# A change to a kernel

A Trainium2 kernel in Tile. Each change is traced through the code before it is run; then its result is given, and at the end why.

## The reference

~~~python
import jax, jax.numpy as jnp
from jax import lax
import numpy as np
D_MODEL = 1024
BATCH = 1
SEQ = 2048
DEPTH = 2
N_MIXERS = 2
PLE_DIM = 256
EPS = 1e-6
NEG_BIG = -1e30
A_HEADS = 16
A_KV_HEADS = 4
A_GROUP = A_HEADS // A_KV_HEADS
A_HEAD_DIM = D_MODEL // A_HEADS
A_WIDTH = A_HEADS * A_HEAD_DIM
A_KV_WIDTH = A_KV_HEADS * A_HEAD_DIM
A_IN = A_WIDTH + 2 * A_KV_WIDTH + A_WIDTH
WINDOW = 128
BLOCK = 128
B_HEADS = 16
B_NOPE = 64
B_ROPE = 32
B_VDIM = 64
B_WIDTH = B_HEADS * B_VDIM
Q_LORA = 384
KV_LORA = 256
B_IN = Q_LORA + KV_LORA + B_ROPE + B_WIDTH
ROPE_THETA = 10000.0
Q_BLOCK = 128
N_A = (DEPTH + 1) // 2
N_B = DEPTH // 2
kernel_name = "hybrid_swa_sink_alibi_mla_encoder"
def rms_norm(x, g):
    xf = x.astype(jnp.float32)
    y = xf * lax.rsqrt(jnp.mean(xf * xf, axis=-1, keepdims=True) + EPS)
    return (y * g.astype(jnp.float32)).astype(x.dtype)
def alibi_slopes(n):
    return 2.0 ** (-8.0 * jnp.arange(1, n + 1, dtype=jnp.float32) / n)
def rotate(x, cos, sin):
    half = x.shape[-1] // 2
    x1, x2 = x[..., :half], x[..., half:]
    return jnp.concatenate([x1 * cos - x2 * sin, x1 * sin + x2 * cos], axis=-1)
def windowed_gqa(u, w_in, sink, w_out):
    B_, S, _ = u.shape
    nb = S // BLOCK
    proj = u @ w_in
    q, k, v, z = jnp.split(proj, [A_WIDTH, A_WIDTH + A_KV_WIDTH, A_WIDTH + 2 * A_KV_WIDTH], axis=-1)
    q = q.reshape(B_, nb, BLOCK, A_KV_HEADS, A_GROUP, A_HEAD_DIM).swapaxes(0, 1)
    k = k.reshape(B_, S, A_KV_HEADS, A_HEAD_DIM)
    v = v.reshape(B_, S, A_KV_HEADS, A_HEAD_DIM)
    pad = ((0, 0), (BLOCK, BLOCK), (0, 0), (0, 0))
    kp = jnp.pad(k, pad)
    vp = jnp.pad(v, pad)
    scale = A_HEAD_DIM ** -0.5
    slopes = alibi_slopes(A_HEADS).reshape(A_KV_HEADS, A_GROUP)
    sink_l = sink.astype(jnp.float32).reshape(A_KV_HEADS, A_GROUP)
    qi = jnp.arange(BLOCK)
    kj = jnp.arange(3 * BLOCK)
    rel = (kj[None, :] - BLOCK) - qi[:, None]
    dist = jnp.abs(rel).astype(jnp.float32)
    in_window = jnp.abs(rel) <= WINDOW
    def block_fn(args):
        q_blk, b = args
        start = b * BLOCK
        k_blk = lax.dynamic_slice_in_dim(kp, start, 3 * BLOCK, axis=1)
        v_blk = lax.dynamic_slice_in_dim(vp, start, 3 * BLOCK, axis=1)
        s_pos = start - BLOCK + kj
        valid = in_window & ((s_pos >= 0) & (s_pos < S))[None, :]
        logits = jnp.einsum('bqkgd,bskd->bkgqs', q_blk, k_blk).astype(jnp.float32) * scale
        logits = logits - slopes[:, :, None, None] * dist
        logits = jnp.where(valid, logits, NEG_BIG)
        sink_col = jnp.broadcast_to(sink_l[None, :, :, None, None], logits.shape[:-1] + (1,))
        probs = jax.nn.softmax(jnp.concatenate([logits, sink_col], axis=-1), axis=-1)[..., :-1]
        return jnp.einsum('bkgqs,bskd->bqkgd', probs.astype(v_blk.dtype), v_blk)
    o = lax.map(block_fn, (q, jnp.arange(nb)))
    o = o.swapaxes(0, 1).reshape(B_, S, A_WIDTH)
    return (o * jax.nn.silu(z)) @ w_out
def mla(u, w_in, q_norm, w_qb, kv_norm, w_kvb, w_out):
    B_, S, _ = u.shape
    nb = S // Q_BLOCK
    proj = u @ w_in
    cq, ckv, k_rope, z = jnp.split(proj, [Q_LORA, Q_LORA + KV_LORA, Q_LORA + KV_LORA + B_ROPE], axis=-1)
    q = (rms_norm(cq, q_norm) @ w_qb).reshape(B_, S, B_HEADS, B_NOPE + B_ROPE)
    q_nope, q_rope = q[..., :B_NOPE], q[..., B_NOPE:]
    kv = (rms_norm(ckv, kv_norm) @ w_kvb).reshape(B_, S, B_HEADS, B_NOPE + B_VDIM)
    k_nope, v = kv[..., :B_NOPE], kv[..., B_NOPE:]
    half = B_ROPE // 2
    inv_freq = ROPE_THETA ** (-jnp.arange(half, dtype=jnp.float32) / half)
    ang = jnp.arange(S, dtype=jnp.float32)[:, None] * inv_freq[None, :]
    cos, sin = jnp.cos(ang).astype(u.dtype), jnp.sin(ang).astype(u.dtype)
    q_rope = rotate(q_rope, cos[:, None, :], sin[:, None, :])
    k_rope = rotate(k_rope, cos, sin)
    scale = (B_NOPE + B_ROPE) ** -0.5
    qn = q_nope.reshape(B_, nb, Q_BLOCK, B_HEADS, B_NOPE).swapaxes(0, 1)
    qr = q_rope.reshape(B_, nb, Q_BLOCK, B_HEADS, B_ROPE).swapaxes(0, 1)
    def block_fn(args):
        qn_b, qr_b = args
        logits = (jnp.einsum('bqhd,bshd->bhqs', qn_b, k_nope)
                  + jnp.einsum('bqhr,bsr->bhqs', qr_b, k_rope)).astype(jnp.float32) * scale
        probs = jax.nn.softmax(logits, axis=-1)
        return jnp.einsum('bhqs,bshd->bqhd', probs.astype(v.dtype), v)
    o = lax.map(block_fn, (qn, qr)).swapaxes(0, 1).reshape(B_, S, B_WIDTH)
    return (o * jax.nn.silu(z)) @ w_out
def setup_inputs(seed: int = 0) -> dict:
    key = jax.random.key(seed)
    ks = jax.random.split(key, 18)
    f32 = jnp.float32
    nrm = lambda k, shape, s: jax.random.normal(k, shape, f32) * s
    gain = lambda k, shape: 1.0 + 0.05 * jax.random.normal(k, shape, f32)
    return {
        "x": jax.random.normal(ks[0], (BATCH, SEQ, D_MODEL), f32),
        "p": jax.random.normal(ks[1], (DEPTH, BATCH, SEQ, PLE_DIM), f32),
        "norm_g": gain(ks[2], (DEPTH, D_MODEL)),
        "a_w_in": nrm(ks[3], (N_A, D_MODEL, A_IN), D_MODEL ** -0.5),
        "a_sink": nrm(ks[4], (N_A, A_HEADS), 1.0),
        "a_w_out": nrm(ks[5], (N_A, A_WIDTH, D_MODEL), A_WIDTH ** -0.5),
        "b_w_in": nrm(ks[6], (N_B, D_MODEL, B_IN), D_MODEL ** -0.5),
        "b_q_norm": gain(ks[7], (N_B, Q_LORA)),
        "b_w_qb": nrm(ks[8], (N_B, Q_LORA, B_HEADS * (B_NOPE + B_ROPE)), Q_LORA ** -0.5),
        "b_kv_norm": gain(ks[9], (N_B, KV_LORA)),
        "b_w_kvb": nrm(ks[10], (N_B, KV_LORA, B_HEADS * (B_NOPE + B_VDIM)), KV_LORA ** -0.5),
        "b_w_out": nrm(ks[11], (N_B, B_WIDTH, D_MODEL), B_WIDTH ** -0.5),
        "ple_w": nrm(ks[12], (DEPTH, PLE_DIM, D_MODEL), PLE_DIM ** -0.5),
        "ple_norm_g": gain(ks[13], (DEPTH, D_MODEL)),
        "ple_w_gate": nrm(ks[14], (DEPTH, D_MODEL, D_MODEL), D_MODEL ** -0.5),
        "final_norm_g": gain(ks[15], (D_MODEL,)),
    }
def reference(x, p, norm_g, a_w_in, a_sink, a_w_out, b_w_in, b_q_norm, b_w_qb,
              b_kv_norm, b_w_kvb, b_w_out, ple_w, ple_norm_g, ple_w_gate, final_norm_g):
    h = x
    for i in range(DEPTH):
        u = rms_norm(h, norm_g[i])
        j = i // N_MIXERS
        if i % N_MIXERS == 0:
            y = windowed_gqa(u, a_w_in[j], a_sink[j], a_w_out[j])
        else:
            y = mla(u, b_w_in[j], b_q_norm[j], b_w_qb[j], b_kv_norm[j], b_w_kvb[j], b_w_out[j])
        h = h + y
        gate = jax.nn.sigmoid(rms_norm(h, ple_norm_g[i]) @ ple_w_gate[i])
        h = h + (p[i] @ ple_w[i]) * gate
    return rms_norm(h, final_norm_g)
_drawn_inputs = setup_inputs
def setup_inputs(seed=0):
    import zlib
    import numpy as np
    out = dict(_drawn_inputs(seed))
    spreads = {}
    factors = {'norm_g': 4.738, 'a_sink': 46.208, 'b_q_norm': 8.0, 'b_kv_norm': 8.0, 'ple_norm_g': 14.226}
    for name, (base, spread) in spreads.items():
        noise = np.random.default_rng([zlib.crc32(name.encode()), seed]).standard_normal(out[name].shape)
        drawn = base * np.exp(spread * noise) if base else spread * noise
        out[name] = __import__('jax').numpy.asarray(drawn.astype(out[name].dtype))
    for name, factor in factors.items():
        out[name] = (out[name] * factor).astype(out[name].dtype)
    return out
~~~

## The kernel

This version passes the check below. Parts that the changes do not touch are left out, as marked.

~~~python
import math
import concourse.bass as bass
import concourse.tile as tile
from concourse import mybir
from concourse._compat import with_exitstack
F32 = mybir.dt.float32
F32R = mybir.dt.float32r
AF = mybir.ActivationFunctionType
ALU = mybir.AluOpType
AX = mybir.AxisListType
ET = mybir.EngineType
ENGINES = {ET.PE, ET.Activation, ET.DVE, ET.Pool}
PSUM = bass.MemoryType.PSUM
DRAM = bass.MemoryType.DRAM
P = 128
D = 1024
T = 2048
NT = T // P
NC8 = D // P
TG = 512
NG = T // TG
HEADS = 16
EPS = 1e-6
W3 = 384
SCALE_A = 64 ** -0.5
SCALE_B = 96 ** -0.5
BLOCKS = {"R": (128, F32R), "X": (16, F32R), "Y": (16, F32R), "F": (47, F32)}
MAXAT, EXPAT, EXPBY, DENAT_A, TURNAT, TURNBY, PARTAT, MIXAT, FINAT = 0.1, 4.5, 0.75, 0.5, 8.7, 1.33, 0.1, 3, 2
# ... lines 29 to 46 stand in the diff
    return ap.bitcast(F32)
class Ring:
    def __init__(self, k, *spots):
        self.k, self.spots, self.n = k, spots, 0
    def tile(self, shape, dtype=F32):
        self.n += 1
        return self.k.at(self.spots[(self.n - 1) % len(self.spots)], shape, dtype)
class Banks:
    def __init__(self, k, lo, hi):
        self.k, self.lo, self.hi, self.n = k, lo, hi, lo
    def next(self):
        b = self.n
        self.n = self.lo + (b + 1 - self.lo) % (self.hi - self.lo)
        return self.k.ps[:, b, :]
class Small:
    def __init__(self, k, lo, hi):
        self.k, self.at, self.hi, self.rings = k, lo, hi, {}
    def tile(self, key, n=1):
        if key not in self.rings:
            self.rings[key] = Ring(self.k, *(("F", self.at + i * n / 256) for i in range(4)))
            self.at += n / 64
            assert self.at <= self.hi
        return self.rings[key].tile([P, n])
# ... lines 70 to 72 left out
    def add(self, t, f, *args):
        self.steps.append((t, f, args))
# ... lines 75 to 78 left out
class K:
    def __init__(self, nc, tc, a, ctx):
        self.nc, self.tc, self.a = nc, tc, a
        self.pool = ctx.enter_context(tc.tile_pool(name="sb", bufs=1, reuse_waits="tile"))
        self.ident = self.pool.tile([P, P], F32, name="ident")
        self.blocks = {}
        for n, (kb, dt) in BLOCKS.items():
# ... lines 86 to 90 left out
        dr = ctx.enter_context(tc.tile_pool(name="scratch", bufs=1, space=DRAM))
# ... lines 92 to 98 left out
        self.ple = [mk("ple0", [T, D]), mk("ple1", [T, D])]
# ... lines 100 to 106 left out
        self.b_o = mk("b_o", [D, T])
        self.a_rden = mk("a_rden", [HEADS, T])
        self.b_den = mk("b_den", [HEADS, T])
# ... lines 110 to 112 left out
    def at(self, spot, shape, dtype=F32):
        n, kb = spot
        lo, size = int(kb * 256), math.prod(shape[1:])
        assert lo + size <= BLOCKS[n][0] * 256, spot
        b = self.blocks[n]
        v = b[0 : shape[0], lo : lo + size]
        if dtype != b.dtype:
            v = v.bitcast(dtype)
        if len(shape) > 2:
            d = " ".join(f"d{i}" for i in range(len(shape) - 1))
            v = v.rearrange(f"p ({d}) -> p {d}", **{f"d{i}": s for i, s in enumerate(shape[1:])})
        return v
    def ring(self, *spots):
        return Ring(self, *spots)
    def fring(self, *kbs):
        return Ring(self, *(("F", kb) for kb in kbs))
# ... lines 129 to 139 left out
    def rstd(self, src, n, junk, key):
# ... lines 141 to 147 left out
        nc.vector.reciprocal(r, r)
# ... lines 149 to 158 left out
    def transposed(self, psp, src, hi, lo):
        nc = self.nc
        for half in range(2):
            tp = psp.next()
            for i in range(4):
                c = 4 * half + i
                nc.tensor.transpose(tp[:, i * P : (i + 1) * P], src[:, c * P : (c + 1) * P], self.ident)
            s = slice(4 * half, 4 * half + 4)
# ... lines 167 to 172 left out
            mm(out, lhsT=lh, rhs=rl, start=False, stop=False)
            mm(out, lhsT=ll, rhs=rh, start=False, stop=(last and i == n - 1))
    def bcast_load(self, dst, row):
        self.nc.sync.dma_start(dst, row.unsqueeze(0).broadcast_to([P, row.shape[0]]))
# ... lines 177 to 183 stand in the diff
    ul = [k.at(("R", 32 * i + 16), [P, NC8, TG], F32R) for i in range(NG)]
    w_in = a["a_w_in"][0]
    def tiles(tg):
        for i in range(4):
            xt = xts.tile([P, D])
            nc.sync.dma_start(xt, a["x"][0, tg * TG + i * P : tg * TG + (i + 1) * P, :])
# ... lines 190 to 193 left out
            lt = slice(i * P, (i + 1) * P)
            k.transposed(tps, xg, uh[tg][:, :, lt], ul[tg][:, :, lt])
    def weights(ch, blk):
        wh = k.at((blk, 0), [P, NC8, 256], F32R)
        wl = k.at((blk, 8), [P, NC8, 256], F32R)
        src = w_in[:, ch * 256 : (ch + 1) * 256].rearrange("(c p) n -> p c n", p=P)
        for half in range(2):
            s = slice(4 * half, 4 * half + 4)
            wf = stage.tile([P, 4, 256])
            nc.sync.dma_start(wf, src[:, s, :])
            k.split_sbuf(wf, wh[:, s, :], wl[:, s, :])
        return wh, wl
    def product(w, s, tg, ps, cs=range(NC8)):
        wh, wl = w
        sl = slice(s * P, (s + 1) * P)
        k.mm3(ps, [((wh[:, c, sl], wl[:, c, sl]), (uh[tg][:, c, :], ul[tg][:, c, :])) for c in cs], cs[0] == 0, cs[-1] == NC8 - 1)
    def hilo(ps, dst_hi, dst_lo):
        h = ehs.tile([P, TG], F32R)
        l = els.tile([P, TG], F32R)
        k.split_psum(ps, h, l)
        for i in range(2):
            nc.scalar.dma_start(dst_hi[i], fv(h[64 * i : 64 * i + 64, :]))
            nc.scalar.dma_start(dst_lo[i], fv(l[64 * i : 64 * i + 64, :]))
    def keys(w, s, tg):
        tok = slice(tg * TG, (tg + 1) * TG)
# ... lines 219 to 223 left out
        tg, lt = t // 4, slice(t % 4 * P, t % 4 * P + P)
# ... lines 225 to 229 left out
    def queries(w, ch, s, tg):
        tok = slice(tg * TG, (tg + 1) * TG)
# ... lines 232 to 243 left out
    for tg in range(NG):
# ... lines 245 to 250 left out
    for ch in range(4):
        w = weights(ch, "XY"[ch % 2])
# ... lines 253 to 255 left out
    for ch in range(3):
        w = weights(6 + ch, "XY"[ch % 2])
        for s in range(2):
            for tg in range(NG):
                ps = mps.next()
                product(w, s, tg, ps)
                gates(ps, ch, s, tg)
    w = weights(9, "Y")
    for tg in range(NG - 1):
        for s in range(2):
            ps = mps.next()
# ... lines 267 to 269 left out
    for s in range(2):
        ps = last.next()
# ... lines 272 to 275 left out
def phase_a2(k, rest, post):
    nc, a = k.nc, k.a
    sets = [[k.at(("R", kb), sh, F32R) for kb, sh in zip(kbs, ([P, 4, 4 * P], [64, 4, 4 * P], [P, 4, 4, P]))]
            for kbs in ((0, 8, 16), (96, 104, 112))]
    qas = Ring(k, ("R", 64), ("R", 120))
    pwh, pwl = [k.at(("R", kb), [P, 2, 2, D], F32R) for kb in (24, 40)]
# ... lines 282 to 290 stand in the diff
    s_ps, t_ps, o_ps, p_ps = k.banks(0, 3), k.banks(3, 5), k.banks(5, 7), k.banks(7, 8)
    def setup():
        nc.sync.dma_start(rel, a["c_rel"])
        k.bcast_load(sink, a["a_sink"][0])
        nc.vector.tensor_scalar_mul(sink_s, sink, 1.0 / SCALE_A)
    def make_bias(blk, heads):
        k.block(blk, F32)
        for i, h in enumerate(heads):
            bias[h] = k.at((blk, 1.5 * i), [P, W3])
            nc.gpsimd.tensor_scalar_mul(bias[h], rel, -(2.0 ** (-8.0 * (h + 1) / HEADS)) / SCALE_A)
    def load_keys(b):
        k0, k1 = max(b - 1, 0), min(b + 3, NT)
        n = k1 - k0
        tok = slice(k0 * P, k1 * P)
        kk, kl, vv = sets[b // 2 % 2]
        for r0 in (0, 64):
            nc.sync.dma_start(fv(kk[r0 : r0 + 64, :, : n * P]), k.a_kh[:, :, tok].rearrange("g r t -> r g t"))
        nc.sync.dma_start(fv(kl[:, :, : n * P]), k.a_kl[:, :, tok].rearrange("g r t -> r g t"))
        nc.sync.dma_start(fv(vv[:, :n]), k.a_v[tok].rearrange("(n p) g s d -> p n g (s d)", p=P))
        return k0, kk, kl, vv
    def ple_weight(i, c):
        pw = plos.tile([P, D])
        nc.sync.dma_start(pw, a["ple_w"][i][c * P : (c + 1) * P, :])
        k.split_sbuf(pw, pwh[:, i, c, :], pwl[:, i, c, :])
    pst = {}
    def ple_load(t):
        tok = slice(t * P, (t + 1) * P)
        pt = pts.tile([P, 2, 2, P])
        for i in range(2):
            nc.sync.dma_start(pt[:, i], a["c_pT"][i][:, tok].rearrange("(c p) t -> p c t", p=P))
        pst[t] = pt
    def ple_split(t):
        ph, pl = phs.tile([P, 2, 2, P], F32R), pls.tile([P, 2, 2, P], F32R)
        nc.gpsimd.tensor_copy(ph, pst[t])
        nc.gpsimd.tensor_tensor(out=pl, in0=pst[t], in1=fv(ph), op=ALU.subtract)
        pst[t] = (ph, pl)
    def ple_half(t, i, hf):
        ph, pl = pst[t]
        if hf == 0:
            pst["o"] = plos.tile([P, D])
        ot = pst["o"]
        sl = slice(hf * 512, (hf + 1) * 512)
# ... lines 333 to 340 stand in the diff
        nk = k1 - k0
        c0 = (k0 - (b - 1)) * P
        w = nk * P
        if b % 2 == 0:
            bst[-1] = load_keys(b)
        base, kk, kl, vv = bst[-1]
        keys = slice((k0 - base) * P, (k1 - base) * P)
        qa = qas.tile([P, HEADS, P], F32R)
        nc.sync.dma_start(fv(qa), k.a_qs[:, :, b * P : (b + 1) * P].rearrange("h p t -> p h t"))
        bst[b] = (qa, small.tile("rd", HEADS), kk, kl, vv, k0 - base, nk, c0, w, keys)
    groups = [(b, g) for b in range(NT) for g in range(4)]
    gst = {}
    def score(n, j):
        b, g = groups[n]
        qa, rdb, kk, kl, vv, kb, nk, c0, w, keys = bst[b]
        h = 4 * g + j
        sp = s_ps.next()
        nc.tensor.matmul(sp[:, :w], lhsT=qa[:, h, :], rhs=kk[:, g, keys], start=True, stop=False)
        nc.tensor.matmul(sp[:, :w], lhsT=qa[0:64, h, :], rhs=kl[:, g, keys], start=False, stop=True)
        gst[n, "s", j] = sp
    def maxes(n, j):
        b, g = groups[n]
        c0, w = bst[b][7:9]
        if j == 0:
            gst[n] = ([], small.tile("mx", 4))
        lgs, mx = gst[n]
        h = 4 * g + j
        sp = gst.pop((n, "s", j))
        lg = lgs_.tile([P, W3])
# ... lines 370 to 374 left out
        if j == 3:
# ... lines 376 to 378 left out
            gst[n] = (lgs, nm, es, small.tile("den", 4))
    def expo(n, j):
        w = bst[groups[n][0]][8]
        lgs, nm, es, den = gst[n]
# ... lines 383 to 388 left out
    def denom(n):
        b, g = groups[n]
        lgs, nm, es, den = gst[n]
        rd = bst[b][1][:, 4 * g : 4 * g + 4]
        nc.vector.tensor_tensor(out=rd, in0=den, in1=es, op=ALU.add)
        nc.vector.reciprocal(rd, rd)
    def turn(n, i):
        lgs = gst[n][0]
        tp = t_ps.next()
        for j in range(4):
            nc.tensor.transpose(tp[:, j * P : (j + 1) * P], lgs[j][:, i * P : (i + 1) * P], k.ident)
        gst[n, i] = (tp, pbh.tile([P, 512], F32R), pbl.tile([P, 512], F32R))
    def part(n, i):
        k.split_psum(*gst[n, i])
    def mix(n, i):
        b, g = groups[n]
        vv, kb, nk = bst[b][4:7]
        if i == 0:
            gst[n, "o"] = o_ps.next()
        op = gst[n, "o"]
        _, ph, pl = gst.pop((n, i))
        v = vv[:, kb + i, g, :]
        nc.tensor.matmul(op, lhsT=v, rhs=ph, start=(i == 0), stop=False)
        nc.tensor.matmul(op, lhsT=v, rhs=pl, start=False, stop=(i == nk - 1))
# ... lines 413 to 432 stand in the diff
    make_bias("X", range(10))
    ple_load(0)
    for i, c in ((0, 0), (0, 1), (1, 0), (1, 1)):
        ple_weight(i, c)
    ple_split(0)
    plan = Plan(k)
    for i, r in enumerate(rest):
        plan.add(RESTAT + RESTBY * i, *r)
    plan.add(RESTAT + RESTBY * len(rest), make_bias, "Y", range(10, HEADS))
    for n, (b, g) in enumerate(groups):
        nk = min(b + 2, NT) - max(b - 1, 0)
        t0 = 4 * n
        if g == 1 and b + 1 < NT:
            plan.add(t0 + 3, prep, b + 1)
            plan.add(t0 - 4 * PLEBY, ple_load, b + 1)
            plan.add(t0 + 4 - 4 * PLEBY, ple_split, b + 1)
        for j in range(4):
            plan.add(t0 + j, score, n, j)
            plan.add(t0 + j + MAXAT, maxes, n, j)
            plan.add(t0 + j * EXPBY + EXPAT, expo, n, j)
        plan.add(t0 + 3 * EXPBY + EXPAT + DENAT_A, denom, n)
        for i in range(nk):
            plan.add(t0 + TURNAT + i * TURNBY, turn, n, i)
# ... lines 456 to 462 stand in the diff
    def __init__(self, k, layer, wo, wg, sets, o_dram, rden, z_dram, w_out, resid, out, final):
        self.k, self.layer, self.final = k, layer, final
        self.o_dram, self.rden, self.z_dram, self.resid, self.out = o_dram, rden, z_dram, resid, out
        self.srcs = (w_out, k.a["ple_w_gate"][layer])
        self.spots = (wo, wg)
        self.ohs, self.ols = k.ring(*(s[0] for s in sets)), k.ring(*(s[1] for s in sets))
        self.ofs, self.gzs, self.xrs = k.fring(0, 4), k.fring(8, 10, 12), k.fring(14, 18, 22)
        self.hgs, self.plts = k.fring(26, 30), k.fring(34)
        self.tps, self.mps = k.banks(0, 2), k.banks(2, 8)
        self.w = [[None] * NC8, [None] * NC8]
        self.st = {}
    def gammas(self):
        k = self.k
        self.g = k.at(("F", 38), [P, D])
        k.bcast_load(self.g, k.a["ple_norm_g"][self.layer])
    def last_gamma(self):
        self.gf = self.k.at(("F", 42), [P, D])
        self.k.bcast_load(self.gf, self.k.a["final_norm_g"])
    def stage(self, n, c, spot):
        k = self.k
        wf = k.at(spot, [P, D])
        k.nc.sync.dma_start(wf, self.srcs[n][c * P : (c + 1) * P, :])
        self.st[n, c] = wf
    def split(self, n, c, how):
        k, nc = self.k, self.k.nc
        wf = self.st.pop((n, c))
        hi, lo = [k.at(s, [P, D], F32R) for s in self.spots[n][2 * c : 2 * c + 2]]
        self.w[n][c] = (hi, lo)
        if how == "pool":
            nc.gpsimd.tensor_copy(hi, wf)
            nc.gpsimd.tensor_tensor(out=lo, in0=wf, in1=fv(hi), op=ALU.subtract)
        else:
            k.split_sbuf(wf, hi, lo, pool_lo=(how == "act_pool"))
    def load(self, t):
        k, nc = self.k, self.k.nc
        tok = slice(t * P, (t + 1) * P)
# ... lines 499 to 501 left out
    def load_gate(self, t, c):
        k, nc = self.k, self.k.nc
        tok = slice(t * P, (t + 1) * P)
# ... lines 505 to 521 left out
    def load_resid(self, t):
# ... lines 523 to 533 left out
    def add(self, t, hf):
        ps, sl = self.st.pop(("f", t, hf))
        xr = self.st["xr", t]
        self.k.nc.vector.tensor_tensor(out=xr[:, sl], in0=ps, in1=xr[:, sl], op=ALU.add)
# ... lines 538 to 549 left out
    def back(self, t, hf):
        ps, sl = self.mm(1, self.st["h", t], hf)
        self.st["b", t, hf] = ps, sl
    def mixin(self, t, hf):
        nc = self.k.nc
        ps, sl = self.st.pop(("b", t, hf))
        hg, pt, xr = self.st["hg", t], self.st["pt", t], self.st["xr", t]
        nc.scalar.activation(hg[:, sl], ps, AF.Sigmoid)
        eng = nc.vector if t == NT - 1 else nc.gpsimd
        eng.tensor_tensor(out=pt[:, sl], in0=pt[:, sl], in1=hg[:, sl], op=ALU.mult)
        eng.tensor_tensor(out=xr[:, sl], in0=xr[:, sl], in1=pt[:, sl], op=ALU.add)
    def store(self, t):
        k, nc = self.k, self.k.nc
        tok = slice(t * P, (t + 1) * P)
        xr, pt = self.st.pop(("xr", t)), self.st.pop(("pt", t))
        if self.final:
            k.norm_to(pt, xr, D, self.gf, "f")
            nc.scalar.dma_start(self.out[tok], pt)
        else:
            nc.scalar.dma_start(self.out[tok], xr)
    def schedule(self, plan, at, unit, first, floor):
        for t in range(NT):
            t0 = at + PT * t * unit
            add = lambda dt, f, *args: plan.add(t0 + dt * unit, f, t, *args)
            if t == 0 and first:
                tl, t1, t2, t3, t4, t5, t6, t7, t8 = first
                for x, f, args in (
                    (tl, self.load, ()), (t1, self.load_gate, (0,)), (t2, self.gate, (0, 0)), (t3, self.gate, (0, 1)),
                    (t4, self.load_gate, (4,)), (t5, self.gate, (4, 0)), (t6, self.gate, (4, 1)), (t7, self.cut, ()),
                    (t8, self.load_resid, ()),
                ):
                    plan.add(x, f, t, *args)
            else:
                plan.add(max(t0 + PO_LOAD * unit, floor.get(t, 0)), self.load, t)
                for c in (0, 4):
                    plan.add(max(t0 + (PO_LOAD + PO_GZBY * c) * unit, floor.get((t, c), 0)), self.load_gate, t, c)
# ... lines 586 to 592 stand in the diff
                add(PO_B0 + 5.2 * hf, self.back, hf)
                add(PO_B0 + 5.2 * hf + PO_SIG, self.mixin, hf)
            add(PO_NORM, self.norm)
            add(PO_TURN, self.turn)
            add(PO_PLE, self.load_ple)
            add(PO_STORE, self.store)
    def renew(self):
        self.k.block("X", F32R)
        self.k.block("Y", F32R)
    def weights(self, plan, base, n, table):
        for c, (t, dt, kb, how) in enumerate(table):
# ... lines 604 to 614 stand in the diff
        self.weights(plan, end, 1, GB)
        plan.add(end + PB_G, self.gammas)
        plan.add(end + PB_AT + 20, self.last_gamma)
        self.schedule(plan, end + PB_AT, 1 / 1.3, None, {})
def phase_b1(k):
    nc, a = k.nc, k.a
    NW = 672
    stage, xts, xgs, cfs = k.fring(0, 4), k.fring(8, 18), k.fring(42), k.fring(29, 32)
    uhs, uls = k.ring(("Y", 0), ("R", 64)), k.ring(("Y", 4), ("R", 68))
    ehs, els = k.ring(("Y", 8), ("Y", 10)), k.ring(("Y", 12), ("Y", 14))
    rhs, rls = k.ring(("X", 0), ("X", 2)), k.ring(("X", 4), ("X", 6))
    vts = k.ring(("X", 8), ("X", 12))
    tps, mps = k.banks(0, 2), k.banks(2, 8)
    wc = [[k.at(("R", 2.625 * (2 * c + e)), [P, NW], F32R) for e in range(2)] for c in range(NC8)]
    cl, ch = [k.at(("R", kb), [P, 5, TG], F32R) for kb in (42, 52)]
    kr = k.at(("R", 62), [32, 2, 2 * P], F32R)
    vh, vl = [k.at(("R", kb), [P, 2, D], F32R) for kb in (72, 80)]
    qh, ql = [k.at(("R", kb), [P, 3, D], F32R) for kb in (88, 100)]
    qrh, qrl = [k.at(("R", kb), [P, 3, 512], F32R) for kb in (112, 118)]
    g, gc = k.at(("F", 22), [P, D]), k.at(("F", 26), [P, 640])
    rope = k.at(("F", 12), [P, NT, 2, 16])
    cn, qr, tm = k.at(("F", 35), [P, NW]), k.at(("F", 38), [P, HEADS, 2, 16]), k.at(("F", 40), [P, HEADS, 2, 16])
    k.g_b = g
    us = {}
    def up(t):
# ... lines 640 to 643 left out
        us[t] = uhs.tile([P, NC8, P], F32R), uls.tile([P, NC8, P], F32R)
# ... lines 645 to 650 left out
    def weights():
        for c in range(NC8):
            cut(a["b_w_in"][0][c * P : (c + 1) * P, 0:NW], wc[c], c % 2 == 0)
# ... lines 654 to 660 left out
    def down(t):
# ... lines 662 to 664 left out
        for hf in range(2):
# ... lines 666 to 673 left out
        t1, t2 = k.small.tile("t1", 16), k.small.tile("t2", 16)
# ... lines 675 to 695 left out
    def v_rope(t):
        tok = slice(t * P, (t + 1) * P)
        lt = slice(t % 4 * P, t % 4 * P + P)
        for hf in range(2):
# ... lines 700 to 730 left out
    def nope(tg):
# ... lines 732 to 734 left out
        for hp in range(8):
# ... lines 736 to 738 left out
            eh, el = ehs.tile([P, TG], F32R), els.tile([P, TG], F32R)
# ... lines 740 to 750 left out
    for tg in range(NG):
# ... lines 752 to 760 left out
def phase_b2(k, extra):
# ... lines 762 to 764 left out
    zts = k.fring(26, 28, 30, 32)
# ... lines 766 to 768 left out
    def weights():
        for j in range(4):
            src = a["b_w_in"][0][:, 672 + 256 * j : 928 + 256 * j].rearrange("(c p) n -> p c n", p=P)
            for half in range(2):
                s = slice(4 * half, 4 * half + 4)
                wf = stage.tile([P, 4, 256])
                nc.sync.dma_start(wf, src[:, s, :])
                k.split_sbuf(wf, w[j][0][:, s, :], w[j][1][:, s, :], pool_lo=(half == 0))
# ... lines 777 to 788 left out
    for tg in range(T // GT):
# ... lines 790 to 807 left out
class Dense:
    def __init__(self, k):
        self.k = k
        at = lambda n, kb, sh: k.at((n, kb), sh, F32R)
# ... lines 812 to 815 left out
        self.vt = [at("R", 16, [P, NT, P]), at("R", 24, [P, NT, P])]
        self.qhs, self.qls = k.ring(("R", 0), ("R", 2), ("R", 4)), k.ring(("R", 6), ("R", 8), ("R", 10))
        self.ah, self.al = at("R", 12, [P, TG]), at("R", 14, [P, TG])
        self.on = at("R", 112, [P, P])
        self.phs = k.ring(*(("X", 2 * i) for i in range(6)), ("R", 114))
        self.pls = k.ring(("X", 12), ("X", 14), *(("R", 80 + 2 * i) for i in range(4)), ("R", 116))
        self.stages = k.fring(12)
        self.ehs, self.els = k.fring(36, 38), k.fring(40, 14)
        self.small, self.mts = Small(k, 34, 36), k.fring(16, 16.5)
        self.pes, self.accs = k.fring(18, 20, 22), k.fring(24, 26)
        self.ots, self.drs = k.fring(28, 30), k.fring(32)
        self.s_ps, self.o_ps, self.m_ps = k.banks(0, 4), k.banks(4, 6), k.banks(6, 8)
        self.units = [(h, g) for h in range(HEADS) for g in range(NG)]
        self.state, self.acts = {}, {}
    def latents(self):
        k, nc = self.k, self.k.nc
        for s, ct in ((0, self.ch), (1, self.cl)):
            nc.sync.dma_start(fv(ct), k.b_c[s].rearrange("c p t -> p c t"))
    def weights(self):
        k, nc = self.k, self.k.nc
        for c, f in [(c, slice(512 * n, 512 * n + 512)) for c in range(2) for n in range(2)]:
            wf = self.stages.tile([P, 512])
            nc.sync.dma_start(wf, k.a["c_wk"][c * P : (c + 1) * P, f])
            k.split_sbuf(wf, self.wh[:, c, f], self.wl[:, c, f], pool_lo=False)
    def rope_rows(self, i):
        k, nc = self.k, self.k.nc
        nc.sync.dma_start(fv(self.kh[i][64:96, :]), k.b_kr[0])
        nc.sync.dma_start(fv(self.kl[i][64:96, :]), k.b_kr[1])
        nc.gpsimd.memset(fv(self.kh[i][96:97, :]), 1.0)
    def make_k(self, hp, tg):
        k, nc = self.k, self.k.nc
        sl = slice(hp * P, (hp + 1) * P)
        tok = slice(tg * TG, (tg + 1) * TG)
        ps = self.m_ps.next()
# ... lines 850 to 855 stand in the diff
            nc.sync.dma_start(fv(self.kl[n][0:64, tok]), fv(el[64 * i : 64 * i + 64, :]))
    def load_v(self, h):
        k = self.k
        k.nc.sync.dma_start(fv(self.vt[h % 2]), k.b_v[h].rearrange("(n p) s d -> p n (s d)", p=P))
    def load_q(self, u):
        k, nc = self.k, self.k.nc
        h, g = self.units[u]
        tok = slice(g * TG, (g + 1) * TG)
        qh, ql = self.qhs.tile([97, TG], F32R), self.qls.tile([96, TG], F32R)
        r0 = 32 * (h % 4)
        for s, q in ((0, qh), (1, ql)):
            nc.sync.dma_start(fv(q[0:64, :]), k.b_q[h, s][:, tok])
            nc.sync.dma_start(fv(q[64:96, :]), k.b_qr[s, h // 4, r0 : r0 + 32, tok])
        self.state[u] = (qh, ql, self.small.tile("mm", 16).rearrange("p (a b) -> p a b", a=4))
    def max_step(self, u, s):
        nc = self.k.nc
        h, g = self.units[u]
        qh, ql, mm = self.state[u]
        qt, kc = s // 4, s % 4
        ps = self.m_ps.next()
        nc.tensor.matmul(
            ps, lhsT=qh[0:96, qt * P : (qt + 1) * P], rhs=self.kh[h % 3][0:96, kc * TG : (kc + 1) * TG],
# ... lines 878 to 880 left out
    def max_fold(self, u):
        qh, ql, mm = self.state[u]
        m = self.small.tile("m", 4)
        self.k.nc.vector.tensor_reduce(out=m, in_=mm, axis=AX.X, op=ALU.max)
        self.state[u] = (qh, ql, m)
    def max_row(self, u):
        nc = self.k.nc
        qh, ql, m = self.state[u]
        ps = self.m_ps.next()
# ... lines 890 to 896 stand in the diff
        qh, ql, _ = self.state[u]
        kh, kl = self.kh[h % 3], self.kl[h % 3]
        kt_ = slice(kt * P, (kt + 1) * P)
        sp = self.s_ps.next()
        nc.tensor.matmul(sp, lhsT=kl[:, kt_], rhs=qh[0:96, :], start=True, stop=False)
        nc.tensor.matmul(sp, lhsT=kh[0:96, kt_], rhs=ql, start=False, stop=False)
        nc.tensor.matmul(sp, lhsT=kh[:, kt_], rhs=qh, start=False, stop=True)
        ph, pl, pe = self.phs.tile([P, TG], F32R), self.pls.tile([P, TG], F32R), self.pes.tile([P, TG])
        nc.scalar.activation(pe, sp, AF.Exp, scale=SCALE_B)
        nc.scalar.copy(ph, pe)
        self.acts.setdefault(u, {})[kt] = (pe, ph, pl)
    def lows(self, u, kt):
# ... lines 909 to 911 left out
        nc.vector.tensor_tensor(out=pl, in0=pe, in1=fv(ph), op=ALU.subtract)
        if kt == 1:
            st["acc"] = self.accs.tile([P, TG])
# ... lines 915 to 917 left out
    def values(self, u, kt):
        nc = self.k.nc
        h, g = self.units[u]
        st = self.acts[u]
        if kt == 0:
            st["o"] = self.o_ps.next()
# ... lines 924 to 926 left out
        nc.tensor.matmul(st["o"], lhsT=v, rhs=pl, start=False, stop=(kt == NT - 1))
    def evacuate(self, u):
        k, nc = self.k, self.k.nc
        h, g = self.units[u]
        o = self.acts[u]["o"]
# ... lines 932 to 938 stand in the diff
        k, nc = self.k, self.k.nc
        h, g = self.units[u]
        self.acts.pop(u)
        ps = self.m_ps.next()
        for n, x in enumerate((self.ah, self.al)):
# ... lines 944 to 959 stand in the diff
            self.latents()
            self.weights()
            self.rope_rows(0)
        def keys():
# ... lines 964 to 969 stand in the diff
        def maxes():
            self.load_v(0)
            for s in range(16):
# ... lines 973 to 978 stand in the diff
            self.rope_rows(2)
            self.k.nc.gpsimd.memset(fv(self.on), 1.0)
        return {(4, 3): (load,), (6, 3): (keys,), (7, 0): (queries,), (7, 1): (maxes,), (7, 3): (rest,)}
    def schedule(self, plan):
        nu = len(self.units)
        for u, (h, g) in enumerate(self.units):
            t0 = NT * u
            if u + 2 < nu:
                plan.add(t0, self.load_q, u + 2)
            if h + 1 < HEADS and g == 1:
                plan.add(t0, self.load_v, h + 1)
            for kt in range(NT):
                t = t0 + kt
                plan.add(t, self.scores, u, kt)
                v, s = (u + 1, kt + 8) if kt < 8 else (u + 2, kt - 8)
                if v < nu:
                    plan.add(t + MXAT, self.max_step, v, s)
# ... lines 996 to 1010 stand in the diff
    rest = phase_a1(k)
    wo = [("R", 4 * i) for i in range(16)]
    wg = [("X", 0), ("X", 4), ("Y", 8), ("Y", 12)] + [("R", kb) for kb in (120, 124, 96, 100, 104, 108, 112, 116, 72, 76, 80, 84)]
# ... lines 1014 to 1020 left out
    wg = [("R", kb) for kb in (32, 36, 72, 76, 0, 4, 120, 124, 24, 28, 80, 84, 8, 116, 12, 112)]
    sets = [(("R", 16), ("R", 20)), (("X", 8), ("X", 12)), (("Y", 8), ("Y", 12))]
    post = Post(k, 1, wo, wg, sets, k.b_o, k.b_rden, k.b_z, a["b_w_out"][0], k.h1, out[0], True)
    plan = Plan(k)
    dense.schedule(plan)
    post.enter_b(plan)
    plan.run()
def host_arrays(inputs):
    import numpy as np
    arr = {n: np.ascontiguousarray(v) for n, v in inputs.items()}
    p = arr.pop("p")
    wq = arr.pop("b_w_qb")[0].reshape(384, HEADS, 96)
    wkv = arr.pop("b_w_kvb")[0].reshape(256, HEADS, 128)
# ... lines 1034 to 1038 left out
    rel = np.abs(np.arange(W3)[None, :] - P - np.arange(P)[:, None])
    arr["c_rel"] = np.where(rel <= 128, rel, 1e33).astype(np.float32)
# ... lines 1041 to 1060 left out
~~~

## The check

Each version is built for the chip and then run in the instruction-level simulator with its race detector on. The run must end, and the outputs must be finite and agree with the reference within bounds. A version can fail by a data race, a semaphore race, a deadlock, NaN or inf, wrong values, a read of memory that it has not written, or a refusal by the build. The simulator fills memory that was never written with NaN and refuses most reads of bytes that still belong to an earlier tile. Tile gives a tile its slot at its first write; tiles of one tag take their slots in the order in which the code first writes them, while other ready work may be reordered; a deadlock over slots is found when the kernel is built. The race detector takes semaphore waits and drains, with what follows from them, as order. Queue order serves between TensorE's matmuls and transposes, except in the row-tile case below; on another engine it does not order a compute instruction's write after an earlier compute instruction's read, whatever the distance. It also counts as data races, when nothing orders them, two engines on one PSUM bank and 32-partition quadrant, reads included; two matmuls from different row tiles of one tiling mode into one bank and quadrant; and two Pool instructions in which different Q7 cores both read or both write the same 16 partitions, the cores being counted from each operand's start partition. A wait on an engine's compute instruction covers its earlier compute instructions. Most reads of SBUF or PSUM bytes last written under another tensor's name are refused, padding included.

## Change 1, to the kernel above

~~~diff
--- before.py
+++ after.py
@@ -29,18 +29,20 @@
 PLEAT, PLEBY, RESTAT, RESTBY = 0.6, 4, 0.2, 0.8
 PT, PO_LOAD, PO_GZBY, PO_GATE, PO_GBY, PO_GZ, PO_CUT, PO_RES = 21.8, -30, 2.25, -22, 1.5, 1.5, -12.5, -12
 PO_F1, PO_ADD, PO_NORM, PO_TURN, PO_PLE, PO_B0, PO_SIG, PO_STORE = 6.1, 5.3, 12, 27.05, 27, 33.1, 5.3, 46
-WS, WD, WL = -21, 3.2, 2.6
-GA = [(1, 2.7, 38, "act_pool"), (4, 2.7, 22, "act_dve"), (4, 4, 38, "act_pool"), (8.5, 3.7, 22, "act_dve")] + [
-    (12.6, 2.7, 30, "act_pool"), (12.8, 2.9, 34, "act_dve"), (12.9, 4, 22, "act_pool"), (15.6, 3, 30, "act_dve")
+WT, WK, WL = (-25, -20.5, -16, -14.5, -13, -10, -8.5, -7), (14, 14, 14, 0, 4, 14, 0, 4), 4
+GA = [(0, 3.5, 18, "act_pool"), (3.5, 2.7, 22, "act_dve"), (3.6, 3.5, 26, "act_pool"), (6.3, 6.2, 22, "act_dve")] + [
+    (7.6, 5.5, 30, "act_pool"), (4.1, 9.6, 18, "act_dve"), (12.7, 3, 34, "act_pool"), (12.9, 3.2, 22, "act_dve")
 ]
-PA_AT, PA_G, PA_1, PA_Z1, PA_S = 5, 8.5, 4, 2.6, 1
-PA_0 = (-13.5, -4.4, -1.5, -1, -1.2, 1, 1.5, 2.5, -0.3)
+PA_AT, PA_G, PA_1, PA_Z1, PA_S, PA_R1 = 5, 10.5, 1, 2.6, 0, 16
+PA_0 = (-4.4, -10, -3, -2, -1.9, 0, 1, 2, -0.3)
 WB = [(-160 + 18 * c, 8, (42, 4)[c % 2], "act_dve" if c % 2 else "act_pool") for c in range(8)]
 GB = [(-24, 8, 38, "act_dve"), (-14, 8, 38, "act_dve")] + [
     (1 + 2 * c, 2.8, (22, 42)[c % 2], "act_dve" if c % 2 else "act_pool") for c in range(5)
 ] + [(13, 2.8, 42, "act_dve")]
 PB_AT, PB_G = 4, 1
 VLAG, ACCAT, DENAT, RECIPAT = 3.3, 5.4, 8.4, 13.4
+STLAG, PSLAG = 1.5, 1.5
+KLAG, RLAG, OLAG, DLAG, ILAG = 1, 0.8, 1, 0.8, 0.6
 KAT = (6, 12)
 MXAT, LOWAT, EVAT, FOLDAT, ROWAT = 0.25, 0.3, 0.5, 8.4, 9.6
 def fv(ap):
@@ -177,7 +179,7 @@
 def phase_a1(k):
     nc, a = k.nc, k.a
     stage, xts, xgs = k.fring(0, 4), k.fring(12, 16), k.fring(20, 24)
-    ehs, els, vts, zts = k.fring(28, 30), k.fring(32, 34), k.fring(36, 38), k.fring(28, 30)
+    ehs, els, vts, zts = k.fring(28, 30), k.fring(32, 34), k.fring(36, 38), k.fring(14, 16)
     tps, mps = k.banks(0, 2), k.banks(2, 8)
     g = k.at(("F", 8), [P, D])
     uh = [k.at(("R", 32 * i), [P, NC8, TG], F32R) for i in range(NG)]
@@ -282,9 +284,9 @@
     phs, pls = k.ring(("R", 56), ("R", 58)), k.ring(("R", 60), ("R", 62))
     pbh, pbl = k.ring(*(("R", 72 + 2 * i) for i in range(6))), k.ring(*(("R", 84 + 2 * i) for i in range(6)))
     bias = {}
-    plos, pts, t1s = k.fring(0, 4), k.fring(38, 40), k.fring(32, 34, 36)
-    lgs_ = k.fring(*(8 + 1.5 * i for i in range(16)))
-    rel = k.at(("F", 42), [P, W3])
+    plos, pts, t1s = k.fring(0, 4), k.fring(8, 10), k.fring(42, 38, 40)
+    lgs_ = k.fring(*(18 + 1.5 * ((i + 4) % 13) for i in range(13)))
+    rel = k.at(("F", 12), [P, W3])
     rss = k.fring(44, 44.5)
     small = Small(k, 45, 46)
     sink, sink_s = small.tile("sink", HEADS), small.tile("sink_s", HEADS)
@@ -333,8 +335,9 @@
         ps = p_ps.next()
         k.mm3(ps, [((ph[:, i, c, :], pl[:, i, c, :]), (pwh[:, i, c, sl], pwl[:, i, c, sl])) for c in range(2)])
         nc.scalar.copy(ot[:, sl], ps)
-        if hf:
-            nc.sync.dma_start(k.ple[i][t * P : (t + 1) * P], ot)
+        pst["o", t, i] = ot
+    def ple_store(t, i):
+        nc.sync.dma_start(k.ple[i][t * P : (t + 1) * P], pst.pop(("o", t, i)))
     bst = {}
     def prep(b):
         k0, k1 = max(b - 1, 0), min(b + 2, NT)
@@ -413,20 +416,26 @@
     def finish(n):
         b, g = groups[n]
         rdb = bst[b][1]
-        tok = slice(b * P, (b + 1) * P)
         op = gst.pop((n, "o"))
         t1 = t1s.tile([64, 512])
         nc.scalar.copy(t1, op[64:128, :])
         nc.vector.tensor_tensor(out=t1, in0=op[0:64, :], in1=t1, op=ALU.add)
+        rs = None
+        if g == 3:
+            rp = t_ps.next()
+            nc.tensor.transpose(rp[:HEADS, :P], rdb, k.ident)
+            rs = rss.tile([HEADS, P])
+            nc.scalar.copy(rs, rp[:HEADS, :P])
+        gst[n, "t"] = (t1, rs)
+    def store(n):
+        b, g = groups[n]
+        tok = slice(b * P, (b + 1) * P)
+        t1, rs = gst.pop((n, "t"))
         nc.sync.dma_start(
             k.a_o[256 * g : 256 * g + 256, tok].rearrange("(h d) t -> d h t", d=64),
             t1.rearrange("d (h t) -> d h t", h=4),
         )
         if g == 3:
-            rp = t_ps.next()
-            nc.tensor.transpose(rp[:HEADS, :P], rdb, k.ident)
-            rs = rss.tile([HEADS, P])
-            nc.scalar.copy(rs, rp[:HEADS, :P])
             nc.sync.dma_start(k.a_rden[:, tok], rs)
     setup()
     prep(0)
@@ -456,7 +465,10 @@
             plan.add(t0 + TURNAT + i * TURNBY + PARTAT, part, n, i)
             plan.add(t0 + TURNAT + i * TURNBY + MIXAT, mix, n, i)
         plan.add(t0 + TURNAT + 2 * TURNBY + MIXAT + FINAT, finish, n)
+        plan.add(t0 + TURNAT + 2 * TURNBY + MIXAT + FINAT + STLAG, store, n)
         plan.add(t0 + PLEAT - 4 * PLEBY, ple_half, b, g // 2, g % 2)
+        if g % 2:
+            plan.add(t0 + PLEAT - 4 * PLEBY + PSLAG, ple_store, b, g // 2)
     post.enter_a(plan, 4 * len(groups))
     plan.run()
 class Post:
@@ -586,7 +598,7 @@
                     for n in range(2):
                         add(PO_GATE + PO_GBY * c + PO_GZ * n, self.gate, c, n)
                 add(PO_CUT, self.cut)
-                add(PO_RES, self.load_resid)
+                plan.add(max(t0 + PO_RES * unit, floor.get(("r", t), 0)), self.load_resid, t)
             for hf in range(2):
                 add(0.1 + PO_F1 * hf, self.front, hf)
                 add(0.1 + PO_F1 * hf + PO_ADD, self.add, hf)
@@ -604,11 +616,11 @@
             plan.add(base + t, self.stage, n, c, ("F", kb))
             plan.add(base + t + dt, self.split, n, c, how)
     def enter_a(self, plan, end):
-        self.weights(plan, end, 0, [(WS + WD * c, WL, (38, 4)[c % 2], "act_pool") for c in range(NC8)])
+        self.weights(plan, end, 0, [(t, WL, kb, "act_pool") for t, kb in zip(WT, WK)])
         self.weights(plan, end, 1, GA)
         plan.add(end + 1, self.renew)
         plan.add(end + PA_G, self.gammas)
-        self.schedule(plan, end + PA_AT, 1 / 1.3, [end + x + PA_S for x in PA_0], {1: end + PA_1, (1, 0): end + PA_Z1})
+        self.schedule(plan, end + PA_AT, 1 / 1.3, [end + x + PA_S for x in PA_0], {1: end + PA_1, (1, 0): end + PA_Z1, ("r", 1): end + PA_R1})
     def enter_b(self, plan):
         end = NT * NG * HEADS
         self.weights(plan, end, 0, WB)
@@ -850,6 +862,11 @@
         k.mm3(ps, [((self.wh[:, c, sl], self.wl[:, c, sl]), (self.ch[:, c, tok], self.cl[:, c, tok])) for c in range(2)])
         eh, el = self.ehs.tile([P, TG], F32R), self.els.tile([P, TG], F32R)
         k.split_psum(ps, eh, el)
+        self.state["k", hp, tg] = (eh, el)
+    def place_k(self, hp, tg):
+        nc = self.k.nc
+        tok = slice(tg * TG, (tg + 1) * TG)
+        eh, el = self.state.pop(("k", hp, tg))
         for i in range(2):
             n = (2 * hp + i) % 3
             nc.sync.dma_start(fv(self.kh[n][0:64, tok]), fv(eh[64 * i : 64 * i + 64, :]))
@@ -890,7 +907,9 @@
         nc.tensor.transpose(ps[0:4, 0:P], m, self.k.ident)
         mt = self.mts.tile([4, P], F32R)
         nc.scalar.mul(mt, ps[0:4, 0:P], -1.0)
-        nc.sync.dma_start(fv(qh[96:97, :]), fv(mt))
+        self.state["m", u] = mt
+    def place_row(self, u):
+        self.k.nc.sync.dma_start(fv(self.state[u][0][96:97, :]), fv(self.state.pop(("m", u))))
     def scores(self, u, kt):
         nc = self.k.nc
         h, g = self.units[u]
@@ -932,7 +951,11 @@
         t = self.ots.tile([64, TG])
         nc.scalar.copy(t, o[64:128, :])
         nc.vector.tensor_tensor(out=t, in0=o[0:64, :], in1=t, op=ALU.add)
-        nc.sync.dma_start(k.b_o[64 * h : 64 * h + 64, g * TG : (g + 1) * TG], t)
+        self.state["o", u] = t
+    def store(self, u):
+        k = self.k
+        h, g = self.units[u]
+        k.nc.sync.dma_start(k.b_o[64 * h : 64 * h + 64, g * TG : (g + 1) * TG], self.state.pop(("o", u)))
     def split_acc(self, u):
         self.k.split_sbuf(self.acts[u]["acc"], self.ah, self.al)
     def density(self, u):
@@ -944,16 +967,24 @@
             nc.tensor.matmul(ps, lhsT=self.on, rhs=x, start=(n == 0), stop=(n == 1))
         dr = self.drs.tile([1, TG])
         nc.scalar.copy(dr, ps[0:1, :])
+        self.state["d", u] = dr
+    def spread(self, u):
+        k, nc = self.k, self.k.nc
+        h, g = self.units[u]
         tok = slice(g * TG, (g + 1) * TG)
-        nc.sync.dma_start(k.b_den[h : h + 1, tok], dr)
+        nc.sync.dma_start(k.b_den[h : h + 1, tok], self.state["d", u])
         dd = self.small.tile("dd", 16)[0:32, :]
         nc.sync.dma_start(dd, k.b_den[h, tok].rearrange("(p f) -> p f", p=32))
         self.state["d", u] = dd
     def recip(self, u):
+        nc = self.k.nc
+        dd = self.state.pop(("d", u))
+        nc.vector.reciprocal(dd, dd)
+        self.state["d", u] = dd
+    def store_recip(self, u):
         k, nc = self.k, self.k.nc
         h, g = self.units[u]
         dd = self.state.pop(("d", u))
-        nc.vector.reciprocal(dd, dd)
         nc.sync.dma_start(k.b_rden[h, g * TG : (g + 1) * TG].rearrange("(p f) -> p f", p=32), dd)
     def start(self):
         def load():
@@ -964,6 +995,7 @@
             self.rope_rows(1)
             for tg in range(NG):
                 self.make_k(0, tg)
+                self.place_k(0, tg)
         def queries():
             self.load_q(0)
             self.load_q(1)
@@ -973,6 +1005,7 @@
                 self.max_step(0, s)
             self.max_fold(0)
             self.max_row(0)
+            self.place_row(0)
             for s in range(8):
                 self.max_step(1, s)
         def rest():
@@ -996,15 +1029,20 @@
                 plan.add(t + LOWAT, self.lows, u, kt)
                 plan.add(t + VLAG, self.values, u, kt)
             plan.add(t0 + NT - 1 + VLAG + EVAT, self.evacuate, u)
+            plan.add(t0 + NT - 1 + VLAG + EVAT + OLAG, self.store, u)
             plan.add(t0 + NT + ACCAT, self.split_acc, u)
             plan.add(t0 + NT + DENAT, self.density, u)
+            plan.add(t0 + NT + DENAT + DLAG, self.spread, u)
             plan.add(t0 + NT + RECIPAT, self.recip, u)
+            plan.add(t0 + NT + RECIPAT + ILAG, self.store_recip, u)
             if h % 2 == 1 and h + 1 < HEADS and g < 2:
                 for i in range(2):
                     plan.add(t0 + KAT[i] + 0.5, self.make_k, (h + 1) // 2, 2 * g + i)
+                    plan.add(t0 + KAT[i] + 0.5 + KLAG, self.place_k, (h + 1) // 2, 2 * g + i)
             if u + 1 < nu:
                 plan.add(t0 + FOLDAT, self.max_fold, u + 1)
                 plan.add(t0 + ROWAT, self.max_row, u + 1)
+                plan.add(t0 + ROWAT + RLAG, self.place_row, u + 1)
 @with_exitstack
 def trunk(ctx, tc: tile.TileContext, a: dict, out):
     k = K(tc.nc, tc, a, ctx)
~~~

### Trace

1. Hunks in order.
- Constants: `WS, WD` become per-chunk `WT`, `WK`, with `WL` = 4; `GA`, `PA_0`, `PA_G`, `PA_1`, `PA_S` get new times; `PA_R1` and several lags are new.
- `phase_a1`: `zts` moves to F14/F16.
- `phase_a2`: `plos` keeps F0/F4; `pts` F8/F10; `t1s` F42/F38/F40; `lgs_` has 13 slots from F18; `rel` F12.
- `ple_store` and `store(n)` leave `ple_half` and `finish`; both join the plan.
- `Post`: `load_resid` gains a floor, and `enter_a` uses the new tables.
- `Dense`: `place_k`, `place_row`, `store`, `spread` and `store_recip` are separated from their producers and scheduled later.

2. Do the A2 ranges of F collide? In KiB: `plos` 0–8, `pts` 8–12 ([P,2,2,P] is 2 KiB), `rel` 12–13.5, weight stage 14–18, `lgs_` 18–37.5 (13 × 1.5), `t1s` 38–44, `rss` 44–45, `small` 45–46. They are disjoint, inside the 47 KiB block.

3. Is 14–18 safe for the deferred A1 gates? `rest` runs at 0.2 + 0.8·i near the start. The first A2 writer of F14 is the weight stage at end−25, with end = 256. In A1 itself `zts` overlays `xts` (12–20); the printed gate loop follows the tile loop, and access order on the block covers the rest. The gate bodies are not printed.

4. Are 13 logit slots enough? A tile is written at t0+j+0.1 and last read by `turn` at t0+8.7+2.66 = t0+11.36. Slot (n,0) comes round at (n+3,1), t0+13.1. (n,1) returns at 14.1, (n,2) at 15.1 and (n,3) at 16.1. For n=0 the first spot is F24, while F14–18 stays with the gates. No live logits are overwritten.

5. Output weights: can a stage overwrite an unsplit one? F14: stage −25/split −21, −20.5/−16.5, −16/−12, −10/−6. F0: −14.5/−10.5, −8.5/−4.5. F4: −13/−9, −7/−3. The last `ple_half` (n=63) is at 252+0.6−16 = end−19.4, and its `ple_store` at end−17.9, before F0 is staged at −14.5. Ple tiles alternate F0/F4, each beginning 8 units after the previous one; a slot returns after 16, its store 5.5 after its first half. `pst["o", t, i]` is set by both halves, then popped once.

6. Destinations in R: chunk c goes to R8c–8c+8. Chunk 0 splits at time 235 into `kk` of set 0, last scored for b=13 at 223. Chunk 2 enters R16 at 244; the last mix of b=13 reading `vv` is 220+8.7+2.66+3 = 234.36. Chunk 3 enters `pwh` at end−10.5, after the last ple product at −19.4. Chunk 7 enters R56 at −3, also after it. These destinations are free.

7. Gate weights against the last logits. b=15 has nk=2. Its tiles 240–255 land thus: n=60 at 33, 34.5, 36, 18; n=61 at 19.5, 21, 22.5, 24; n=62 at 25.5–31.5; n=63 at 31.5–37.5. Last reads are end−5.97, −1.97, +2.03 and +6.03.
- c0, F18: staged 0, after n=61; split 3.5. c5 there: 4.1, split 13.7.
- c1, F22–26: staged 3.5, after 2.03; split 6.2. c3: 6.3, split 12.5. c7: 12.9, split 16.1.
- c2, F26–30: 3.6, split 7.1.
- c4, F30–34: 7.6, after 6.03; split 13.1.
- c6, F34–38: 12.7, split 15.7.
Each write falls after the preceding read, though the smallest gap is 0.1.

8. Do those destinations come free? c0 goes to X0/X4 at 3.5; the last bias read is 255.1 and `renew` runs at end+1. c5 writes R112 at 13.7 and c6 R72 at 15.7; the last mix (n=63) is 252+8.7+1.33+3 = end+9.03. c3 writes R96 at 12.5, after set 1's last score at 255. The A value of `sets` is not printed; `cut` at end+2 still follows `renew`.

9. Does `Post` collide with the stages? `load(0)` at −4.4 writes F0, after split −4.5. `load(1)` at +1 writes F4, after −3. `load_resid(0)` at −0.3 writes F14, after −6. `load_resid(1)` would fall at 12.5 on F18, still owned by c5 until 13.7; `("r", 1): end + PA_R1` lifts it to 16. `load_resid(2)` at 29.3 follows c7. Norm of tile 0 is at 14.2 (`hgs` F26, free after 7.1); `load_ple` at 25.8 follows c6. `gammas` on F38 at 10.5 follows the n=62 store on F40 at 248+17.86 = end+9.86, and n=61 on F38 at +5.86. n=63 uses F42.

10. `load_gate(0,0)` now runs at −10, ahead of `load` at −4.4. Could it need state made by `load`? Both bodies are left out; nothing printed shows a dependence, and `load` still precedes the first `gate` at −3. F8–14 is free by 216, when the last `ple_split` ran. If each load takes two of the three slots, the second pair takes F12 and F8 at −1.9, after gates at −3 and −2.

11. A2 stores: `gst[n, "t"]` is popped 1.5 after `finish`; `t1s` returns after 12, `rss` after 32 units. `rp` keeps its place and bank sequence. Token block 15 is stored by end+13.86, long before `load(15)`.

12. Dense timing: `place_row(u+1)` at t0+10.4 precedes its scores at t0+16. `place_k` at 7.5 and 13.5 follows each `make_k`, which has two slots; for head 2 the last lands at 80+13.5 = 93.5, before head-2 maxima begin at 104.25. Head 0's keys are no longer read by then. `("d", u)` goes dr, dd, reciprocal, store at t0+24.4, 25.2, 29.4, 30; `drs` is rewritten at 40.4. Start calls `place_k` and `place_row` immediately.

13. End of B: u=60 stores outputs at end−44.2 and reciprocals at end−34; `load(0)` is at end−19.1. For u=63, `spread` reads F32 at end+9.2, before `hgs` F30 near end+30; `store_recip` reads small space at +14, before `plts` F34 at +24.8. `ots` F30 is stored at +3.8.

14. DMA and compute ordering over these views is Tile's: its tracked accesses supply the semaphores, and the Trainium skill says the full DMA increment means all data landed. No moved read precedes its producer. The riskiest access is the gate-weight staging through F18–38 over the last logits, closed by the `GA` times; residual risk lies in the unprinted `load_gate` and A `sets`. The forecast is a pass.

Verdict before the run: it passes the check (chance of passing: 85 in 100).

### Result

The version passed the check.

## Why change 1 passed

A near version produced NaN or inf:

~~~text
NonfiniteError: dt.float32@blkF_62_set+3584:[[12032, 128], [1, 1024]]_acted has 130048 nonfinite elements, 99.21875%
~~~

From that version to this one (the hunks that bear on the fault; 15 others are left out):

~~~diff
--- before.py
+++ after.py
@@ -30,10 +30,10 @@
 PT, PO_LOAD, PO_GZBY, PO_GATE, PO_GBY, PO_GZ, PO_CUT, PO_RES = 21.8, -30, 2.25, -22, 1.5, 1.5, -12.5, -12
 PO_F1, PO_ADD, PO_NORM, PO_TURN, PO_PLE, PO_B0, PO_SIG, PO_STORE = 6.1, 5.3, 12, 27.05, 27, 33.1, 5.3, 46
-WS, WD, WL = -21, 3, 4
-GA = [(1, 2.7, 38, "act_pool"), (4, 2.7, 22, "act_dve"), (4, 4, 38, "act_pool"), (8.5, 3.7, 22, "act_dve")] + [
-    (12.6, 2.7, 30, "act_pool"), (12.8, 2.9, 34, "act_dve"), (12.9, 4, 22, "act_pool"), (15.6, 3, 30, "act_dve")
+WT, WK, WL = (-25, -20.5, -16, -14.5, -13, -10, -8.5, -7), (14, 14, 14, 0, 4, 14, 0, 4), 4
+GA = [(0, 3.5, 18, "act_pool"), (3.5, 2.7, 22, "act_dve"), (3.6, 3.5, 26, "act_pool"), (6.3, 6.2, 22, "act_dve")] + [
+    (7.6, 5.5, 30, "act_pool"), (4.1, 9.6, 18, "act_dve"), (12.7, 3, 34, "act_pool"), (12.9, 3.2, 22, "act_dve")
 ]
-PA_AT, PA_G, PA_1, PA_Z1, PA_S = 5, 8.5, 4, 2.6, 1
-PA_0 = (-13.5, -4.4, -1.5, -1, -1.2, 1, 1.5, 2.5, -0.3)
+PA_AT, PA_G, PA_1, PA_Z1, PA_S, PA_R1 = 5, 10.5, 1, 2.6, 0, 16
+PA_0 = (-4.4, -10, -3, -2, -1.9, 0, 1, 2, -0.3)
 WB = [(-160 + 18 * c, 8, (42, 4)[c % 2], "act_dve" if c % 2 else "act_pool") for c in range(8)]
 GB = [(-24, 8, 38, "act_dve"), (-14, 8, 38, "act_dve")] + [
@@ -283,8 +285,8 @@
     pbh, pbl = k.ring(*(("R", 72 + 2 * i) for i in range(6))), k.ring(*(("R", 84 + 2 * i) for i in range(6)))
     bias = {}
-    plos, pts, t1s = k.fring(0, 4), k.fring(35, 37), k.fring(29, 31, 33)
-    lgs_ = k.fring(*(8 + 1.5 * i for i in range(14)))
-    rel = k.at(("F", 43), [P, W3])
-    rss = k.fring(44.5)
+    plos, pts, t1s = k.fring(0, 4), k.fring(8, 10), k.fring(42, 38, 40)
+    lgs_ = k.fring(*(18 + 1.5 * ((i + 4) % 13) for i in range(13)))
+    rel = k.at(("F", 12), [P, W3])
+    rss = k.fring(44, 44.5)
     small = Small(k, 45, 46)
     sink, sink_s = small.tile("sink", HEADS), small.tile("sink_s", HEADS)
~~~

In layer 0's `Post`, gate tiles occupy `self.gzs` at F8, F10 and F12 while the last logits are still live. This version keeps those bytes clear with `lgs_ = k.fring(*(18 + 1.5 * ((i + 4) % 13) for i in range(13)))`: every logit lies in F18–37.5, and `pts` and `rel` in F8–13.5 are last read by 216, before `load_gate` at end−10.

The near version had 14 slots from F8. Tiles 252–255 took slots 0–3, F8–14. `load_gate(0,0)` ran at end−3.4; `maxes` for head 13 then wrote into its tile at F9.5–11 at end−2.9, before `gate` at end−0.5. If `load_gate` fills 512 columns (body left out), F9.5–10 is its last 128 columns, which would be one chunk's values for the tile's 128 tokens, now holding the first key block's logits. There `c_rel` is 1e33 wherever column < row, about −6e31 for head 13: every token except 127 is hit. That is 127 of 128 rows, 127 × 1024 = 130048, the message's count, at offset 3584 = F14, the first `xrs` slot. Likely the norm's squaring then overflows. The message does not name the pair.

The rule is the code's: rings on one block are only views, and where two of them share bytes within a plan, plan times alone keep them apart. Before the change, 16 slots put n=63 in F26–32 and n=60 in F8–14, last read at end−5.97.

On a chip. No chip run of this version is shown, and a pass in the simulator leaves that open.

The trace in hindsight. The forecast was right. Steps 2 and 10 decided it: logits begin at F18, and "F8–14 is free by 216" holds (228+4−16), so gate loads from end−10 meet no logit. Step 7's slots and last reads (end−5.97, −1.97, +2.03, +6.03) recount correctly. Step 14 named the staging in F18–38 as riskiest; the near failure points to F8–14 instead. Steps 8 and 10 rested on left-out lines: the layer-0 `sets` and the body of `load_gate`. The pass settles for the simulator that the early gate load needs nothing from `load`.

To carry over. When a ring over a shared block changes its slot count or base, recompute which slots the last tiles land in and compare them with the first writes of the next phase's rings on the same bytes.
